# A change to a kernel

A Trainium2 kernel in raw Bass. Each change is traced through the code before it is run; then its result is given, and at the end why.

## The inputs

From the reference program:

~~~python
D_MODEL = 1024
BATCH = 1
SEQ = 256
DEPTH = 1
DA_GROUPS = ((128, 1), (512, 4), (2048, 16))
DA_HEADS = 4
DA_HEAD_DIM = 128
DA_WIDTH = DA_HEADS * DA_HEAD_DIM
DA_BLOCK = 128
GLA_HEADS = 4
GLA_KEY_DIM = D_MODEL // 2
GLA_VALUE_DIM = D_MODEL
GLA_DK = GLA_KEY_DIM // GLA_HEADS
GLA_DV = GLA_VALUE_DIM // GLA_HEADS
GLA_GATE_RANK = 16
GLA_GATE_NORMALIZER = 16.0
GLA_CHUNK = 64
N_EXPERTS = 32
TOP_K = 4
D_FF = D_MODEL
SWIGLU_ALPHA = 1.702
SWIGLU_LIMIT = 7.0
MOE_BLOCK = 128
RMS_EPS = 1e-5
NEG_INF = -1e30
IN_SPLITS = (3 * len(DA_GROUPS) * DA_WIDTH, GLA_KEY_DIM, GLA_KEY_DIM, GLA_VALUE_DIM,
             GLA_VALUE_DIM, GLA_GATE_RANK, 2 * D_MODEL)
IN_WIDTH = sum(IN_SPLITS)
IN_OFFSETS = tuple(sum(IN_SPLITS[:i + 1]) for i in range(len(IN_SPLITS) - 1))
kernel_name = "hybrid_dilated_gla_moe_block"
_drawn_inputs = setup_inputs
def setup_inputs(seed: int = 0) -> dict:
    key = jax.random.key(seed)
    ks = jax.random.split(key, 17)
    f32 = jnp.float32
    def nrm(k, shape, fan_in):
        return jax.random.normal(k, shape, f32) * (fan_in ** -0.5)
    def gain(k, shape):
        return 1.0 + 0.02 * jax.random.normal(k, shape, f32)
    def small(k, shape, scale):
        return scale * jax.random.normal(k, shape, f32)
    return {
        'x': jax.random.normal(ks[0], (BATCH, SEQ, D_MODEL), f32),
        'ln1_w': gain(ks[1], (DEPTH, D_MODEL)),
        'w_in': nrm(ks[2], (DEPTH, D_MODEL, IN_WIDTH), D_MODEL),
        'w_gk2': nrm(ks[3], (DEPTH, GLA_GATE_RANK, GLA_KEY_DIM), GLA_GATE_RANK),
        'b_gk2': small(ks[4], (DEPTH, GLA_KEY_DIM), 0.1),
        'gla_norm_w': gain(ks[5], (DEPTH, GLA_DV)),
        'w_proj_a': nrm(ks[6], (DEPTH, DA_WIDTH, D_MODEL), DA_WIDTH),
        'w_proj_b': nrm(ks[7], (DEPTH, GLA_VALUE_DIM, D_MODEL), GLA_VALUE_DIM),
        'w_out': nrm(ks[8], (DEPTH, D_MODEL, D_MODEL), D_MODEL),
        'ln2_w': gain(ks[9], (DEPTH, D_MODEL)),
        'w_router': nrm(ks[10], (DEPTH, D_MODEL, N_EXPERTS), D_MODEL),
        'b_router': small(ks[11], (DEPTH, N_EXPERTS), 0.01),
        'w_up': nrm(ks[12], (DEPTH, N_EXPERTS, D_MODEL, 2 * D_FF), D_MODEL),
        'b_up': small(ks[13], (DEPTH, N_EXPERTS, 2 * D_FF), 0.02),
        'w_down': nrm(ks[14], (DEPTH, N_EXPERTS, D_FF, D_MODEL), D_FF),
        'b_down': small(ks[15], (DEPTH, N_EXPERTS, D_MODEL), 0.02),
        'lnf_w': gain(ks[16], (D_MODEL,)),
    }
def setup_inputs(seed=0):
    import zlib
    import numpy as np
    out = dict(_drawn_inputs(seed))
    spreads = {}
    factors = {'b_up': 5.306, 'b_down': 6.133, 'lnf_w': 2.859}
    for name, (base, spread) in spreads.items():
        noise = np.random.default_rng([zlib.crc32(name.encode()), seed]).standard_normal(out[name].shape)
        drawn = base * np.exp(spread * noise) if base else spread * noise
        out[name] = __import__('jax').numpy.asarray(drawn.astype(out[name].dtype))
    for name, factor in factors.items():
        out[name] = (out[name] * factor).astype(out[name].dtype)
    return out
~~~

## The kernel

This version passes the check below. Parts that the changes do not touch are left out, as marked.

~~~python
from contextlib import ExitStack
import concourse.bass as bass
from concourse import mybir
ALU = mybir.AluOpType
ACT = mybir.ActivationFunctionType
AX_X = mybir.AxisListType.X
F32 = mybir.dt.float32
F32R = mybir.dt.float32r
BF16 = mybir.dt.bfloat16
I32 = mybir.dt.int32
P = 128
D = 1024
SEQ = 256
TT = SEQ // P
KT = D // P
# ... lines 16 to 21 left out
NCH = SEQ // CH
RANK = 16
E = 32
TOPK = 4
CAP = 64
# ... lines 27 to 31 left out
CHUNK = 4096
RING = 6
QKV_CHUNKS = 3 * NG
C_GQ, C_GK, C_GV, C_GOG, C_MERGE, C_PA, C_PB, C_WO, DENSE = 9, 10, 11, 13, 15, 19, 20, 22, 24
UNITS = 2 * DENSE
PROJ_UNITS = 2 * C_PA
U_PA, U_PB, U_WO = 2 * C_PA, 2 * C_PB, 2 * C_WO
NATURAL = tuple(c for c in range(DENSE) if (c < QKV_CHUNKS and c % 3 == 2) or (c >= C_GV and c != C_PA))
HALF = CHUNK // 2
DENSE_RING = 2
# ... lines 42 to 44 left out
UP_CHUNKS, DOWN_CHUNKS = 4, 2
PER_EXPERT = UP_CHUNKS + DOWN_CHUNKS
PLACES = RING + 2
TURN_CHUNKS = UNROLL * PER_EXPERT
ROUND_CHUNKS = E * PER_EXPERT
MAX_ROUNDS = SEQ // CAP
GLR_COL = 9 * 512 + 6 * 512
NEXT = MAX_ROUNDS * E
assert TURN_CHUNKS % PLACES == 0 and DENSE % DENSE_RING == 0 and DENSE_RING + 1 + SPLITS == RING
S_ATT = 17
S_GLR, S_Z, S_KT, S_GLA, S_OBT = 15, 25, 29, 30, 35
def layer(nc, x, ln1_w, w_in, w_gk2, b_gk2, gla_norm_w, w_proj_a, w_proj_b, w_out,
          ln2_w, w_router, b_router, w_up, b_up, w_down, b_down, lnf_w, out):
    ctx = ExitStack()
    with ctx:
# ... lines 60 to 63 left out
        ring = sb("ring", [P, RING, CHUNK])
        ring_at = nc.sbuf_base - RING * CHUNK * 4
        slot_at = [ring_at + n * CHUNK * 4 for n in range(RING)]
        x_split = nc.alloc_sbuf_tensor_at("x_split", [P, 2, KT, SEQ], F32R, offset=slot_at[DENSE_RING])
        w_split = nc.alloc_sbuf_tensor_at("w_split", [P, SPLITS, 2, HALF], F32R, offset=slot_at[DENSE_RING + 1])
        h_sb = sb("h_sb", [P, TT, D])
        xnT = sb("xnT", [P, KT, SEQ])
        xnT_at = nc.sbuf_base - D * TT * 4
        glr_split = nc.alloc_sbuf_tensor_at("glr_split", [P, 2, KT, RANK], F32R, offset=xnT_at)
# ... lines 73 to 79 stand in the diff
        v_at = at(V0, 3072).rearrange("p (g t c) -> p g t c", g=NG, t=TT)
        xs = at(0, 2048).rearrange("p (t c) -> p t c", t=TT)
        ln1_b = at(V0, D)
        merge = at(MERGE0, 4096).rearrange("p (g j t c) -> p g j t c", g=2, j=2, t=TT)
        t1, t2, t3, t4 = (at(TMP0 + 1024 * i, 1024) for i in range(4))
        k_nat = at(TMP0, 512).rearrange("p (h d) -> p h d", h=NH)
        k_edge = at(TMP0 + 2048, 512).rearrange("p (h t) -> p h t", h=NH)
        q_edge = at(TMP0 + 2560, 512).rearrange("p (h t) -> p h t", h=NH)
        state = at(STATE0, 1024).rearrange("p (h e) -> p h e", h=NH)
        gqT = at(G0, 1024)
        gkT = at(G0 + 1024, 1024)
# ... lines 91 to 97 stand in the diff
        bias_f = arena[0:E, G0:G0 + 3 * D]
        prob = at(T0, 1152).rearrange("p (g c) -> p g c", g=NG)
        probT = at(T0 + 1152, 1152).rearrange("p (g b q) -> p g b q", g=NG, b=3)
        dist = at(T0, 384).bitcast(I32)
        dmod = at(T0 + 384, 384).bitcast(I32)
        pick_i = at(T0 + 768, NEXT).bitcast(I32)
        resets = at(T0, 1024)
        g_o = at(T0, 2048).rearrange("p (t c) -> p t c", t=TT)
        oaT = at(T0 + 2304, 1024).rearrange("p (h t) -> p h t", h=NH)
        attT = at(T0 + 3328, 1024).rearrange("p (a c) -> p a c", a=TT * NH)
# ... lines 108 to 114 stand in the diff
            assert place[0] <= G0
            return at(place[0] - count, count)
        xin = moe(1024).rearrange("p (b k s) -> p b k s", b=2, k=KT)
        glu_c, sig_c, lin_c, act_c, actT = (moe(512) for _ in range(5))
        sel_g = moe(2 * TT * CAP).rearrange("p (t s) -> p t s", t=TT)
        def moe_r(name, shape, count):
            place[0] += count
            assert place[0] <= G0
            return nc.alloc_sbuf_tensor_at(name, shape, F32R, offset=arena_at + 4 * (place[0] - count))
        sel0 = sel_g[:, :, 0:CAP]
        selT = moe_r("selT", [P, 2, SEQ], 2 * SEQ)
        y_split = moe_r("y_split", [P, 2, 512], 1024)
        y_last = nc.alloc_sbuf_tensor_at("y_last", [P, 2, 512], F32R, offset=arena_at + 4 * 2048)
        h_high = nc.alloc_sbuf_tensor_at("h_high", [P, TT, D], F32R, offset=arena_at)
# ... lines 129 to 137 stand in the diff
        ones = sb("ones", [P, P], BF16)
        causal = sb("causal", [P, P], I32)
        slot_no = sb("slot_no", [P, P])
        pick = sb("pick", [P, NEXT])
        vec_r = sb("vec_r", [KT + NH, P])
        vecT = sb("vecT", [P, 2 * KT + NH])
        ln2P = sb("ln2P", [P, KT])
        glr_w = sb("glr_w", [P, KT, RANK])
        glrT = sb("glrT", [RANK, SEQ])
# ... lines 147 to 153 stand in the diff
        ssq4 = sb("ssq4", [P, TT, 3])
        warm = sb("warm", [P, 2])
        slot_no1 = sb("slot_no1", [P, CAP])
        rstd = sb("rstd", [P, 2])
        a_max = sb("a_max", [P, 3])
# ... lines 159 to 178 left out
        sel = sb("sel", [P, TT, CAP], BF16)
        g_slot = sb("g_slot", [P, 2])
        pickL = sb("pickL", [P, UNROLL, CAP], BF16)
        ones64 = sb("ones64", [P, CAP])
        ps = [ctx.enter_context(nc.psum_tensor(f"ps{i}", [P, 512], F32)) for i in range(8)]
        slot_loaded = [sem(f"slot_loaded{i}") for i in range(RING)]
        chunk_in = [sem(f"chunk_in{i}") for i in range(PLACES)]
        chunk_used, half_used = sem("chunk_used"), sem("half_used")
        early_in = [sem(f"early_in{i}") for i in range(6)]
        ln2P_in = sem("ln2P_in")
# ... lines 189 to 198 left out
        w_high_ok, w_low_ok, x_high_ok, x_low_ok = (
            sem(n) for n in ("w_high_ok", "w_low_ok", "x_high_ok", "x_low_ok"))
        proj_done, proj_out, tile_done = sem("proj_done"), sem("proj_out"), sem("tile_done")
        oa_high_ok, oa_low_ok, ob_low_ok, mixed_low_ok = (
            sem(n) for n in ("oa_high_ok", "oa_low_ok", "ob_low_ok", "mixed_low_ok"))
# ... lines 204 to 251 left out
        def half_chunk(u):
            c = u // 2
            tiles = 4 if c == C_PA else KT
            w = ring[:, c % DENSE_RING, :].rearrange("p (k n) -> p k n", k=tiles)
# ... lines 256 to 259 left out
        def split_w(u, part):
            tiles = 4 if u // 2 == C_PA or u // 2 in NATURAL else KT
            return w_split[:, u % SPLITS, part, :].rearrange("p (k n) -> p k n", k=tiles)
        def tiles_done(c):
            return NATURAL.index(c) + 1
        O_BANK = ((5, 2), (6, 7))
# ... lines 266 to 277 stand in the diff
              .then_inc(chunk_in[n % PLACES], 16)
        half_place = xnT[:, :, :].rearrange("p k t -> p (k t)")
        def place_half(n, half):
            return chunk_at[n][:, half * HALF:half * HALF + HALF]
        first_down_at = ((half_place, place_half(0, 0)), (place_half(0, 1), place_half(1, 0)))
        def load_down_half(sp, e, d, half, dst, landed):
# ... lines 284 to 291 stand in the diff
            return (TURN_CHUNKS if last else up_end(u) + DOWN_CHUNKS)
        @block.sync
        def _(sp):
            sp.dma_start(h_sb[:, 0, :], x[0, 0:P, :]).then_inc(x_in[0], 16)
            sp.dma_start(ln1_b, ln1_w.broadcast_to([P, D])).then_inc(ln1_in, 16)
            def small_loads():
                sp.dma_start(vec_r[0:KT, :], ln2_w[0].rearrange("(k p) -> k p", p=P)).then_inc(vec_in, 16)
                sp.dma_start(vec_r[KT:KT + NH, :], b_gk2[0].rearrange("(k p) -> k p", p=P)).then_inc(vec_in, 16)
                sp.dma_start(bias_f[:, 0:2 * D], b_up[0]).then_inc(bias_in, 16)
                sp.dma_start(bias_f[:, 2 * D:3 * D], b_down[0]).then_inc(bias_in, 16)
                sp.dma_start(glr_w[:, :, :],
                             w_in[0].rearrange("(k p) n -> p k n", p=P)[:, :, GLR_COL:GLR_COL + RANK]).then_inc(glr_in, 16)
                sp.dma_start(gk2_sb, w_gk2[0]).then_inc(gk2_in, 16)
# ... lines 305 to 312 stand in the diff
                if c >= DENSE_RING:
                    sp.wait_ge(w_low_ok, 2 * (c - DENSE_RING + 1))
                dst = ring[:, c % DENSE_RING, :].rearrange("p (k n) -> p k n", k=4 if c == C_PA else KT)
                if c == 0:
                    sp.dma_start(dst[:, :, 0:256], dense_src(0)[:, :, 0:256]).then_inc(first_half_in, 16)
                    sp.dma_start(dst[:, :, 256:512], dense_src(0)[:, :, 256:512]).then_inc(slot_loaded[0], 16)
                    continue
                sp.dma_start(dst, dense_src(c)).then_inc(slot_loaded[c % DENSE_RING], 16)
                if c == C_PB + 1:
                    sp.wait_ge(obT_ps, 4)
                    sp.wait_ge(oa_low_ok, 1)
                    load_up(sp, 0, 0, 0)
# ... lines 325 to 342 stand in the diff
                    load_down(sp, e, d, n + d)
            def one_turn(e, base, steps, first=0):
                for u in range(first, steps):
                    up_chunks(e + (u + 1), base, UP_CHUNKS + PER_EXPERT * u)
                    down_chunks(e + u, base, UP_CHUNKS + PER_EXPERT * u + UP_CHUNKS)
# ... lines 348 to 351 left out
            load_down_half(sp, 0, 0, 1, first_down_at[0][1], chunk_in[0])
            sp.wait_ge(chunk_used, 1)
            load_down_half(sp, 0, 1, 0, first_down_at[1][0], early_in[1])
            sp.wait_ge(half_used, 2)
            load_down_half(sp, 0, 1, 1, first_down_at[1][1], chunk_in[1])
            for c in range(UP_CHUNKS):
                sp.wait_ge(half_used, 3 + c)
                load_up_half(sp, 2, c, 0, place_half(2 + c, 0), early_in[2 + c])
                sp.wait_ge(chunk_used, 3 + c)
                load_up_half(sp, 2, c, 1, place_half(2 + c, 1), chunk_in[2 + c])
            down_chunks(1, 0, 3 * UP_CHUNKS + DOWN_CHUNKS)
            sp.wait_ge(chunk_used, 2 * UP_CHUNKS + DOWN_CHUNKS)
# ... lines 364 to 369 left out
            with sp.If(rounds > 1):
                with sp.Fori(1, rounds) as r:
                    up_chunks(0, r * ROUND_CHUNKS - PLACES, PLACES - DOWN_CHUNKS)
# ... lines 373 to 378 left out
            sp.wait_ge(chunk_used, last_turn * TURN_CHUNKS + (end - PLACES + 1))
            load_down(sp, E - 1, 0, end)
            sp.wait_ge(chunk_used, last_turn * TURN_CHUNKS + (end + 1 - PLACES + 1))
            rows = w_down[0, E - 1, 512:1024, :].rearrange("(p s) n -> p s n", s=4)
            dst = chunk_at[PLACES - 1].rearrange("p (s n) -> p s n", s=4)
            sp.dma_start(dst[:, 0:3, :], rows[:, 0:3, :]).then_inc(chunk_in[PLACES - 1], 16)
            sp.dma_start(dst[:, 3, :], rows[:, 3, :]).then_inc(last_part_in, 16)
        @block.gpsimd
        def _(pool):
            pool.memset(ident[:, :], 0.0).then_inc(ident_ok, 1)
            pool.wait_ge(ident_ok, 1)
            pool.affine_select(out=ident[:, :], in_=ident[:, :], compare_op=ALU.not_equal, fill=1.0, base=0,
                               pattern=[[-1, P]], channel_multiplier=1).then_inc(ident_ok, 1)
            pool.iota(dist[:, 0:P], [[-1, P]], base=0, channel_multiplier=1).then_inc(dist_ok, 1)
            pool.iota(dist[:, P:384], [[-1, SEQ]], base=P, channel_multiplier=1).then_inc(dist_ok, 1)
            pool.iota(pick_i, [[-1, NEXT]], base=2 * NEXT, channel_multiplier=1).then_inc(dist_ok, 1)
            pool.iota(slot_no[:, :], [[0, 2], [1, CAP]], base=0, channel_multiplier=0,
# ... lines 396 to 403 left out
            pool.affine_select(out=before[:, :], in_=before[:, :], compare_op=ALU.is_gt, fill=0.0, base=0,
                               pattern=[[1, P]], channel_multiplier=-1).then_inc(const_ok, 1)
            pool.affine_select(out=causal[:, :], in_=causal[:, :], compare_op=ALU.is_ge, fill=0, base=0,
                               pattern=[[1, P]], channel_multiplier=-1).then_inc(const_ok, 1)
            pool.memset(decay[:, :, :, :], 1.0).then_inc(const_ok, 1)
            pool.iota(slot_no1[:, :], [[1, CAP]], base=1, channel_multiplier=0,
# ... lines 410 to 412 left out
            for g in range(NG):
                for cols, base, n in ((slice(0, P), 0, P), (slice(P, 384), P, SEQ)):
                    m = masks[:, g, cols]
                    pool.affine_select(out=m, in_=m, compare_op=ALU.is_ge, fill=NEG, base=base,
# ... lines 417 to 419 left out
            pool.affine_select(out=m, in_=m, compare_op=ALU.is_ge, fill=NEG, base=GROUPS[0][0] - P,
                               pattern=[[1, SEQ]], channel_multiplier=-1).then_inc(mask_ok, 1)
# ... lines 422 to 431 left out
        def _(act):
            act.dma_start(h_sb[:, 1, :], x[0, P:SEQ, :]).then_inc(x_in[1], 16)
# ... lines 434 to 436 left out
            act.activation(xs[:, 1, :], h_sb[:, 1, :], ACT.Square, accum_out=ssq[:, 1:2]).then_inc(sq1_ok, 1)
            act.wait_ge(ssq_ok, 1)
            act.activation(rstd[:, 0:1], ssq[:, 0:1], ACT.Sqrt, bias=epsc[:, 0:1], scale=1.0 / D).then_inc(root_ok, 1)
            act.wait_ge(sq1_ok, 1)
            act.activation(rstd[:, 1:2], ssq[:, 1:2], ACT.Sqrt, bias=epsc[:, 0:1], scale=1.0 / D).then_inc(root_ok, 1)
            def w_high(u):
                c = u // 2
                if u == 1 or u % 2 == 0:
                    act.wait_ge(slot_loaded[c % DENSE_RING], 16 * (c // DENSE_RING + 1))
                if u >= SPLITS:
                    act.wait_ge(proj_done, u - SPLITS + 1)
                act.activation(split_w(u, 0), half_chunk(u), ACT.Copy).then_inc(w_high_ok, 1)
            for n in range(4):
                t, j = n // 2, n % 2
                if n == 2:
                    act.wait_ge(first_half_in, 16)
                    act.activation(split_w(0, 0)[:, :, 0:P], half_chunk(0)[:, :, 0:P], ACT.Copy).then_inc(w_part_ok, 1)
                act.wait_ge(xT_ps, n + 1)
                part = (slice(4 * j, 4 * j + 4), slice(t * P, t * P + P))
                act.activation(x_split[:, 0, part[0], part[1]], ps[2 + n][:, :].rearrange("p (k t) -> p k t", k=4),
                               ACT.Copy).then_inc(x_high_ok, 1)
            act.activation(split_w(0, 0)[:, :, P:2 * P], half_chunk(0)[:, :, P:2 * P], ACT.Copy).then_inc(w_high_ok, 1)
            for u in range(1, SPLITS):
                w_high(u)
            def projection_out(u):
                c, s = u // 2, u % 2
                if c in NATURAL:
                    if s == 0:
                        return
                    for t in range(TT):
# ... lines 467 to 474 left out
                        if c < QKV_CHUNKS:
                            dst = v_at[:, c // 3, t, :]
                        else:
                            first = C_GV if c < C_GOG else C_GOG
                            dst = (gv if c < C_GOG else gog)[:, t, (c - first) * 512:(c - first) * 512 + 512]
                        act.activation(dst, ps[t][:, :], ACT.Copy).then_inc(proj_out, 1)
# ... lines 481 to 483 left out
                if c < QKV_CHUNKS and c % 3 < 2:
                    dst = qkT[:, c % 3, c // 3, 2 * s:2 * s + 2, :]
                else:
                    if u == 2 * C_GQ:
                        act.wait_ge(pick_ok, 1)
                    dst = (gqT if c == C_GQ else gkT)[:, s * 512:s * 512 + 512]
# ... lines 490 to 492 left out
                act.activation(dst, src, ACT.Copy).then_inc(proj_out, 1)
            def mix_high(j):
                for t in range(TT):
                    act.wait_ge(mixT_ps, TT * j + TT)
                    act.activation(mixed_high[:, 4 * j:4 * j + 4, t * P:t * P + P],
                                   ps[MIX_BANK[j][t]][:, :].rearrange("p (k t) -> p k t", k=4), ACT.Copy)\
# ... lines 499 to 504 left out
            def probT_out(h):
                act.wait_ge(at_pT_ps, h + 1)
                flat = probT.rearrange("p g b q -> p (g b q)")
                act.activation(flat[:, 0:512], ps[6][:, :], ACT.Copy).then_inc(at_pT, 1)
                act.activation(flat[:, 512:1024], ps[7][:, :], ACT.Copy).then_inc(at_pT, 1)
                act.activation(flat[:, 1024:1152], ps[2][:, 256:384], ACT.Copy).then_inc(at_pT, 1)
# ... lines 511 to 521 left out
            def k_nat_out():
                act.wait_ge(kT_ps, 1)
                act.activation(k_nat, ps[6][:, :].rearrange("p (h d) -> p h d", h=NH), ACT.Copy).then_inc(kn_ok, 1)
            def o_evac(t):
# ... lines 526 to 528 left out
                for half in range(2):
                    act.activation(g_o[:, t, half * 512:half * 512 + 512], ps[O_BANK[t][half]][:, :], ACT.Copy)\
                       .then_inc(o_out, 1)
            for u in range(UNITS):
# ... lines 533 to 548 left out
                if u == S_GLR:
                    act.wait_ge(glr_ps, 1)
                    act.activation(glrT[:, :], ps[5][0:RANK, 0:SEQ], ACT.Copy).then_inc(glr_ok, 1)
# ... lines 552 to 560 left out
                if u == S_GLA + 1:
                    o_evac(0)
                    o_evac(1)
                if u == S_GLA + 3:
                    act.wait_ge(o_ssq, 1)
# ... lines 566 to 571 stand in the diff
                                       ps[bank][:, :].rearrange("p (k t) -> p k t", k=2), ACT.Copy).then_inc(obT_ok, 1)
                if u == S_OBT - 1:
                    act.wait_ge(o_norm, TT * NH)
                    act.activation(oa_split[:, 0, :, :], oaT[:, :, :], ACT.Copy).then_inc(oa_high_ok, 1)
            act.activation(warm[:, 0:1], epsc[:, 0:1], ACT.Sqrt).then_inc(warmed, 1)
            def squares(n):
                t, first, cols = SHARE[n]
                act.wait_ge(h2_ok, n + 1)
                act.activation(at(TMP0 + t * D + first, cols), h_sb[:, t, first:first + cols], ACT.Square,
# ... lines 581 to 584 left out
            act.activation(rstd[:, 0:1], ssq[:, 0:1], ACT.Sqrt, bias=epsc[:, 0:1], scale=1.0 / D).then_inc(h2_root, 1)
            squares(3)
            squares(4)
            act.wait_ge(ssq4_ok, 5)
            act.wait_ge(part_ok, 1)
# ... lines 590 to 597 stand in the diff
            act.wait_ge(lg_shift, 1)
            act.activation(gate[:, :, :], gate[:, :, :], ACT.Exp).then_inc(lg_exp, 1)
            act.activation(warm[:, 1:2], epsc[:, 0:1], ACT.Sigmoid).then_inc(warmed, 1)
            for t in range(TT):
                act.wait_ge(res_ok[t], 1)
                act.activation(xs2p[:, 1, t, :], xres[t], ACT.Copy).then_inc(mid_ok, 1)
            for t in range(TT):
                act.wait_ge(low_ok[t], 1)
            act.dma_start(lnf, lnf_w.rearrange("(a n) -> a n", a=1).broadcast_to([P, D])).then_inc(lnf_in, 16)
            act.wait_ge(turns_ok, 1)
            last_turn = act.value_load(turns_i[0:1, 0:1], min_val=TURNS - 1, max_val=TURNS * MAX_ROUNDS - 1)
            def one_hot_out(n1, par, bank=5):
                act.wait_ge(selT_ps, n1)
                act.wait_ge(selT_ok, n1)
                act.activation(selT_f[:, :], ps[bank][:, 0:SEQ], ACT.Copy, accum_out=g_slot[:, par:par + 1])\
# ... lines 613 to 616 left out
            def expert_act(i, u):
# ... lines 618 to 620 left out
                act.activation(actT, ps[2][:, :], ACT.Copy).then_inc(actT_ok, 1)
                sigmoid(at_n(2))
                one_hot_out(at_n(1), u % 2)
                act.wait_ge(chunk_used, i * TURN_CHUNKS + down_end(u, False))
                act.wait_ge(selT_out, at_n(1))
                act.activation(y_split[:, 0, :], ps[3][:, :], ACT.Copy, scale=g_slot[:, u % 2:u % 2 + 1])\
# ... lines 627 to 636 left out
            act.activation(actT, ps[2][:, :], ACT.Copy).then_inc(actT_ok, 1)
            act.wait_ge(xin_ps, n_last(4))
            act.wait_ge(scat_ok, last_turn * (4 * UNROLL) + 4 * (UNROLL - 2))
            act.activation(ident_r[:, :], ident[:, :], ACT.Copy).then_inc(ident_r_ok, 1)
            for q in range(4):
                cols = slice((q % 2) * 512, (q % 2) * 512 + 512)
                act.activation(h_high[:, q // 2, cols], h_sb[:, q // 2, cols], ACT.Copy).then_inc(h_high_ok, 1)
# ... lines 644 to 646 left out
            act.activation(act_last, ps[2][:, :], ACT.Copy).then_inc(actT_ok, 1)
            one_hot_out(n_last(4), 1, 0)
            act.activation(warm[:, 0:1], epsc[:, 0:1], ACT.Sqrt).then_inc(root_warm, 1)
            act.wait_ge(chunk_used, last_turn * TURN_CHUNKS + down_end(UNROLL - 2, False))
            act.wait_ge(selT_out, n_last(3))
            act.activation(y_split[:, 0, :], ps[3][:, :], ACT.Copy, scale=g_slot[:, 0:1]).then_inc(y_out, 1)
            act.wait_ge(chunk_used, last_turn * TURN_CHUNKS + down_end(UNROLL - 1, True))
            act.wait_ge(selT_out, n_last(4))
            act.activation(y_last[:, 0, :], ps[1][:, :], ACT.Copy, scale=g_slot[:, 1:2]).then_inc(y_out, 1)
            def last_square(q, piece):
                act.wait_ge(sum_ps, q + 1)
                act.activation(at(piece * 512, 512), ps[SUM_BANK[q]][:, :], ACT.Square,
                               accum_out=ssq4[:, q // 2, q % 2:q % 2 + 1]).then_inc(last_sq, 1)
            def last_square_root(t):
                act.wait_ge(last_ssq, t + 1)
                act.activation(rstd[:, t:t + 1], ssq[:, t:t + 1], ACT.Sqrt, bias=epsc[:, 0:1], scale=1.0 / D)\
# ... lines 663 to 672 left out
            for q in range(4):
                cols = slice((q % 2) * 512, (q % 2) * 512 + 512)
                act.wait_ge(out_ok, q + 1)
                act.dma_start(out_v[:, q // 2, cols], h_sb[:, q // 2, cols]).then_inc(stored, 16)
            act.wait_ge(stored, 16 * 4)
        @block.vector
        def _(dve):
# ... lines 680 to 686 left out
            dve.tensor_tensor_reduce(xs[:, 0, :], h_sb[:, 0, :], h_sb[:, 0, :], 1.0, 0.0, ALU.mult, ALU.add,
# ... lines 688 to 699 left out
            def w_low(u):
                dve.wait_ge(w_high_ok, u + 1)
                dve.tensor_tensor(split_w(u, 1), half_chunk(u), split_w(u, 0).bitcast(F32), ALU.subtract)\
                   .then_inc(w_low_ok, 1)
# ... lines 704 to 711 left out
            def prepare(u):
# ... lines 713 to 719 left out
                if u == 3:
                    dve.wait_ge(vecT_ps, 1)
                    dve.tensor_copy(vecT[:, KT:2 * KT + NH], ps[6][:, 0:KT + NH]).then_inc(vecT_ok, 1)
# ... lines 723 to 743 left out
            def share_T(n):
                t, first, cols = SHARE[n]
                at_col = 256 if n == 4 else 0
# ... lines 747 to 808 left out
            def attention_out(h):
                dve.wait_ge(at_o_ps, h + 1)
                dve.tensor_copy(oaT[:, h, :], ps[2][:, 0:SEQ]).then_inc(at_o, 1)
# ... lines 812 to 853 left out
            for u in range(UNITS):
# ... lines 855 to 932 left out
                if u == S_OBT - 1:
                    dve.wait_ge(oa_high_ok, 1)
                    dve.tensor_tensor(oa_split[:, 1, :, :], oaT[:, :, :], oa_split[:, 0, :, :].bitcast(F32),
                                      ALU.subtract).then_inc(oa_low_ok, 1)
# ... lines 937 to 955 left out
            def gathered(par):
                dve.tensor_tensor(xin[:, par, :, :], ps[4][:, :].rearrange("p (k s) -> p k s", k=KT),
                                  ln2P[:, :].unsqueeze(2).broadcast_to([P, KT, CAP]), ALU.mult).then_inc(xin_ok, 1)
# ... lines 959 to 974 left out
            dve.tensor_scalar(ssq[:, 1:2], ssq[:, 1:2], 1.0 / D, EPS, ALU.mult, ALU.add).then_inc(part_ok, 1)
# ... lines 976 to 989 left out
            def choose_gated(n):
                for t in range(TT):
                    dve.tensor_scalar(sel_g[:, t, :], slot_no[:, :], slots[:, t, bass.ds(n, 1)],
                                      gates[:, t, bass.ds(n, 1)], ALU.is_equal, ALU.mult).then_inc(sel_g_ok, 1)
            def one_hot_T(n1, par):
                dve.wait_ge(selT_out, n1)
                dve.tensor_scalar(selT[:, par, :], selT_f, 0.0, None, ALU.is_gt).then_inc(selT_ok, 1)
            choose_slots(1)
            dve.wait_ge(ln2P_in, 16)
            for half, ready in enumerate((xin_half_ps, xin_ps)):
                tiles, count = slice(half * 2, 2 + half * 6), 2 + half * 4
                dve.wait_ge(ready, 1)
                dve.tensor_tensor(xin[:, 0, tiles, :],
                                  ps[(4, 2)[half]][:, 0:count * CAP].rearrange("p (k s) -> p k s", k=count),
                                  ln2P[:, tiles].unsqueeze(2).broadcast_to([P, count, CAP]), ALU.mult)\
                   .then_inc((xin_half_ok, xin_ok)[half], 1)
            for t in range(TT):
                dve.wait_ge(hi_ok, t + 1)
                dve.tensor_tensor(xres[t], xs2[:, t, :], xs2p[:, 0, t, :], ALU.subtract).then_inc(res_ok[t], 1)
            for t in range(TT):
                dve.wait_ge(mid_ok, t + 1)
                dve.tensor_tensor(xs2p[:, 2, t, :], xres[t], xs2p[:, 1, t, :], ALU.subtract).then_inc(low_ok[t], 1)
# ... lines 1012 to 1050 left out
            def expert_dve(i, u):
# ... lines 1052 to 1056 left out
                dve.wait_ge(chunk_used, i * TURN_CHUNKS + up_end(u))
# ... lines 1058 to 1070 left out
            dve.wait_ge(chunk_used, UP_CHUNKS)
# ... lines 1072 to 1086 left out
            dve.wait_ge(chunk_used, last_turn * TURN_CHUNKS + up_end(UNROLL - 2))
# ... lines 1088 to 1100 left out
            def scaled(q):
                cols = slice((q % 2) * 512, (q % 2) * 512 + 512)
                dve.wait_ge(sum_ps, q + 1)
                dve.tensor_tensor(h_sb[:, q // 2, cols], ps[SUM_BANK[q]][:, :], lnf[:, cols], ALU.mult).then_inc(scaled_ok, 1)
# ... lines 1105 to 1130 left out
        def _(pe):
            def mm(dst, lhsT, rhs, start, stop):
                return pe.matmul(dst, lhsT, rhs, start=start, stop=stop, skip_group_check=True)
# ... lines 1134 to 1153 left out
            def first_projection():
                pe.wait_ge(x_high_ok, 4)
                pe.wait_ge(w_part_ok, 1)
                for a, b in ((0, 0), (0, 1), (1, 0)):
                    if b:
                        pe.wait_ge(x_low_ok, 4)
                    if a:
                        pe.wait_ge(w_low_ok, 1)
# ... lines 1162 to 1168 left out
            def projection(u):
                c = u // 2
                pe.wait_ge(w_low_ok, u + 1)
# ... lines 1172 to 1186 left out
                for m in range(2):
                    dst = ps[u % 2][:, m * SEQ:m * SEQ + SEQ]
# ... lines 1189 to 1192 left out
            def branch_a(u):
                pe.wait_ge(w_low_ok, u + 1)
                if u == U_PA:
                    pe.wait_ge(oa_low_ok, 1)
# ... lines 1197 to 1205 left out
            def branch_b(u):
                pe.wait_ge(w_low_ok, u + 1)
                pe.wait_ge(ob_low_ok, 4)
                j, last = (u - U_PB) // 2, (u - U_PB) % 2
# ... lines 1210 to 1225 left out
            def mixers_out(u, t, first=0, cols=512):
                pe.wait_ge(w_low_ok, u + 1)
# ... lines 1228 to 1244 left out
            def at_transposes(h):
# ... lines 1246 to 1248 left out
                for n in range(3 * NG):
                    dst = (ps[6][:, n * P:n * P + P] if n < 4 else ps[7][:, (n - 4) * P:(n - 3) * P] if n < 8
# ... lines 1251 to 1273 left out
            def gla_within(t, done):
                for h in range(NH):
                    ins = mm(o_bank(t, h), attT[:, NH * t + h, :], gv[:, t, h * DV:h * DV + DV], h % 2 == 0, done)
                return ins
            def gla_update():
                for h in range(NH):
                    ins = mm(ps[3 + h // 2][:, (h % 2) * DV:(h % 2) * DV + DV], k_nat[:, h, :],
                             gv[:, 0, h * DV:h * DV + DV], True, True)
                ins.then_inc(upd_ps, 1)
            def gla_across():
                for h in range(NH):
                    ins = mm(o_bank(1, h), q_edge[:, h, :], state[:, h, :], False, True)
                ins.then_inc(o_ps, 1)
            first_projection()
            for u in range(PROJ_UNITS):
                if u:
                    projection(u)
                if u == 1:
                    pe.wait_ge(vec_in, 32)
                    nv = KT + NH
# ... lines 1294 to 1304 left out
                if u == S_GLR:
                    pe.wait_ge(glr_split_ok, 1)
                    for k in range(KT):
                        ins = product(ps[5][0:RANK, 0:SEQ], [glr_split[:, i, k, :] for i in range(2)],
                                      [x_split[:, i, k, :] for i in range(2)], k == 0, k == KT - 1)
                    ins.then_inc(glr_ps, 1)
                if u == S_Z:
                    pe.wait_ge(glr_ok, 1)
                    pe.wait_ge(gk2_in, 16)
                    for h in range(NH):
                        ins = mm(ps[3 + h // 2][:, (h % 2) * SEQ:(h % 2) * SEQ + SEQ], gk2_sb[:, h * DK:h * DK + DK],
# ... lines 1316 to 1342 left out
            def h_transposed(n):
                pe.wait_ge(h2_ok, n + 1)
                t, first, cols = SHARE[n]
                at_col = 256 if n == 4 else 0
                for m in range(cols // P):
                    ins = pe.transpose(ps[B_BANK[min(n, 3)]][:, at_col + m * P:at_col + m * P + P],
                                       h_sb[:, t, first + m * P:first + m * P + P], ident[:, :])
                ins.then_inc(x2T_ps, 1)
            def logits(n):
                pe.wait_ge(x2T_ok, n + 1)
                t, first, cols = SHARE[n]
                for k in range(first // P, (first + cols) // P):
                    ins = mm(ps[6][:, t * E:t * E + E], xnT[:, k, t * P:t * P + P], router_w[:, k, :],
                             k == 0 and t == 0, k == KT - 1)
# ... lines 1357 to 1361 left out
            def half_bank(bank, half):
                return ps[bank][half * CAP:half * CAP + CAP, :]
            def bias(bank, n, first):
                for half in range(2):
                    mm(half_bank(bank, half), pickL[:, n, :],
                       bias_p[:, first + half * 512:first + half * 512 + 512], True, False)
            def up_bias(m):
                bias(0, m % UNROLL, 0)
                bias(1, m % UNROLL, D)
            def keep_warm(count):
                for _ in range(count):
# ... lines 1373 to 1381 stand in the diff
                ins = mixers_out(u, 0)
                if (u - U_WO) % 2:
                    ins.then_inc(tile_done, 1)
                if u == U_WO:
                    mix_transposed(1)
# ... lines 1387 to 1403 left out
            mm(ps[3][:, 0:E], before[:, :], taken_b[:, 0, :], True, True).then_inc(count_ps, 1)
# ... lines 1405 to 1412 left out
            bias(FIRST_BANK[1], 0, D)
            pe.wait_ge(taken_ok, 2)
            mm(ps[3][:, E:2 * E], before[:, :], taken_b[:, 1, :], True, False)
            mm(ps[3][:, E:2 * E], ones[:, :], taken_b[:, 0, :], False, True).then_inc(count_ps, 1)
            first_gather(0, range(6, KT))
# ... lines 1418 to 1421 left out
            def gather():
                for k in range(KT):
                    for n in range(PIECES * TT):
                        ins = mm(ps[4][:, k * CAP:k * CAP + CAP], xs2p[:, n // TT, n % TT, k * P:k * P + P],
# ... lines 1426 to 1432 left out
            def scatter(n4, par, t):
                if t:
                    pe.wait_ge(scat_ok, n4 + 2)
                for piece in range(2):
                    for half in range(2):
                        rows = slice(half * CAP, half * CAP + CAP)
                        ins = mm(ps[6 + half][:, :], selT[rows, par, t * P:t * P + P], y_split[rows, piece, :],
                                 piece == 0, piece == 1)
                        if piece == 1:
# ... lines 1442 to 1447 stand in the diff
                    for half in range(2):
                        col = (2 * s + side) * D + half * 512
                        ins = mm(half_bank(banks[side], half), xin[:, m % 2, 2 * c + s, :], w[:, col:col + 512],
                                 False, last_of_all)
                return ins
            def first_up():
                for c in range(UP_CHUNKS):
                    chunk_landed(0, c)
                    if c == 1:
                        for t in range(TT):
                            ins = mm(ps[3][:, 2 * E:3 * E], ones[:, :], taken_b[:, t, :], t == 0, t == 1)
# ... lines 1459 to 1461 left out
                    if c == 0:
                        first_gather(1, range(6, KT)).then_inc(xin_ps, 1)
                    up_part(0, 0, c, c, 1, FIRST_BANK, c == UP_CHUNKS - 1).then_inc(chunk_used, 1)
                    if c == UP_CHUNKS - 2:
                        pe.wait_ge(sel_ok, TT)
# ... lines 1467 to 1476 stand in the diff
                    if c < half_signals:
                        ins.then_inc(half_used, 1)
                    up_part(i, m, first + c, c, 1, (0, 1), c == UP_CHUNKS - 1).then_inc(chunk_used, 1)
                    if between is not None:
                        between(c)
            def first_down():
                hidden = actT.rearrange("p (k s) -> p k s", k=4)
                bias(3, 0, 2 * D)
                pe.wait_ge(actT_ok, 1)
                for d in range(DOWN_CHUNKS):
                    pe.wait_ge(early_in[d], 16)
                    chunk_landed(0, 2 * UP_CHUNKS + d)
                    for k in range(4):
                        w = first_down_at[d][k // 2]
                        for half in range(2):
                            col = (k % 2) * D + half * 512
                            ins = mm(half_bank(3, half), hidden[:, k, d * CAP:d * CAP + CAP], w[:, col:col + 512],
                                     False, d == 1 and k == 3)
                    ins.then_inc(chunk_used, 1)
            def down(i, u, last, bank=3, source=None, between=None):
                first = down_end(u, last) - DOWN_CHUNKS
                hidden = (actT if source is None else source).rearrange("p (k s) -> p k s", k=4)
# ... lines 1499 to 1505 stand in the diff
                            pe.wait_ge(last_part_in, 16)
                        for half in range(2):
                            ins = mm(half_bank(bank, half), hidden[:, k, d * CAP:d * CAP + CAP],
                                     w[:, k * D + half * 512:k * D + half * 512 + 512], False, d == 1 and k == 3)
                    ins.then_inc(chunk_used, 1)
                    if between is not None:
                        between(d)
# ... lines 1513 to 1518 left out
            def h_kept(q):
                pe.wait_ge(h_low_ok, q + 1)
                t, cols = q // 2, slice((q % 2) * 512, (q % 2) * 512 + 512)
                mm(ps[SUM_BANK[q]][:, :], ident_r[:, :], h_high[:, t, cols], True, False)
                mm(ps[SUM_BANK[q]][:, :], ident_r[:, :], h_low[:, t, cols], False, False)
            def share_kept(par, y, piece, t):
                for half in range(2):
                    rows = slice(half * CAP, half * CAP + CAP)
                    ins = mm(ps[SUM_BANK[2 * t + half]][:, :], selT[rows, par, t * P:t * P + P], y[rows, piece, :],
# ... lines 1528 to 1530 left out
            def expert_pe(i, u, first=False, halves_landed=False):
                def at_n(k):
                    return i * UNROLL + (u + k)
                def first_between(c):
                    if c == 0:
                        act_transposed(at_n(1))
                if not first:
                    act_transposed(at_n(1))
# ... lines 1539 to 1548 stand in the diff
                pe.wait_ge(sel_ok, i * (TT * UNROLL) + TT * (u + 2))
                gather()
                one_hot_transposed(i * (TT * UNROLL) + TT * (u + 1))
                scatter(i * (4 * UNROLL) + 4 * u, (u + 1) % 2, 1)
                if first:
# ... lines 1554 to 1558 left out
            for u in range(UNROLL):
                expert_pe(0, u, first=u == 0, halves_landed=u == 1)
            last_turn = pe.value_load(turns_i[0:1, 0:1], min_val=TURNS - 1, max_val=TURNS * MAX_ROUNDS - 1)
            with pe.Fori(1, last_turn) as i:
                for u in range(UNROLL):
                    expert_pe(i, u)
            for u in range(UNROLL - 2):
                expert_pe(last_turn, u)
# ... lines 1567 to 1576 stand in the diff
            pe.wait_ge(scat_ok, last_turn * (4 * UNROLL) + 4 * (UNROLL - 2))
            pe.wait_ge(selT_ok, n_last(3))
            pe.wait_ge(ident_r_ok, 1)
            up(last_turn, UNROLL - 1, up_end(UNROLL - 2) - UP_CHUNKS, between=h_between)
            pe.wait_ge(actT_ok, n_last(3))
# ... lines 1582 to 1592 left out
            down(last_turn, UNROLL - 2, False, between=down_between)
# ... lines 1594 to 1606 left out
_INS = ["x", "ln1_w", "w_in", "w_gk2", "b_gk2", "gla_norm_w", "w_proj_a", "w_proj_b", "w_out",
        "ln2_w", "w_router", "b_router", "w_up", "b_up", "w_down", "b_down", "lnf_w"]
def kernel(**inputs):
# ... lines 1610 to 1619 left out
    out = nc.dram_tensor("out_dram", (1, SEQ, D), _mybir.dt.float32, kind="ExternalOutput").ap()
# ... lines 1621 to 1623 left out
~~~

## The check

Each version is built for the chip and then run in the instruction-level simulator with its race detector on. The run must end, and the outputs must be finite and agree with the reference within bounds. A version can fail by a data race, a semaphore race, a deadlock, NaN or inf, wrong values, a read of memory that it has not written, or a refusal by the build. The simulator fills memory that was never written with NaN and refuses most reads of bytes that still belong to an earlier tile. The race detector takes semaphore waits and drains, with what follows from them, as order. Queue order serves between TensorE's matmuls and transposes, except in the row-tile case below; on another engine it does not order a compute instruction's write after an earlier compute instruction's read, whatever the distance. It also counts as data races, when nothing orders them, two engines on one PSUM bank and 32-partition quadrant, reads included; two matmuls from different row tiles of one tiling mode into one bank and quadrant; and two Pool instructions in which different Q7 cores both read or both write the same 16 partitions, the cores being counted from each operand's start partition. A wait on an engine's compute instruction covers its earlier compute instructions. Most reads of SBUF or PSUM bytes last written under another tensor's name are refused, padding included.

## Change 1, to the kernel above

~~~diff
--- before.py
+++ after.py
@@ -73,7 +73,7 @@
         arena = sb("arena", [P, 19712])
         arena_at = nc.sbuf_base - 19712 * 4
         QK0, V0, MERGE0, TMP0, STATE0 = 0, 6144, 0, 4096, 8192
-        G0, T0 = 9216, 15360
+        G0, T0, M0 = 9216, 15360, 17408
         def at(offset, count):
             return arena[:, offset:offset + count]
         qkT = at(QK0, 6144).rearrange("p (w g h t) -> p w g h t", w=2, g=NG, h=NH)
@@ -91,7 +91,7 @@
         gv = at(G0 + 2048, 2048).rearrange("p (t c) -> p t c", t=TT)
         gog = at(G0 + 4096, 2048).rearrange("p (t c) -> p t c", t=TT)
         oa_split = nc.alloc_sbuf_tensor_at("oa_split", [P, 2, NH, SEQ], F32R, offset=arena_at + 4 * (TMP0 + 2048))
-        ob_high = nc.alloc_sbuf_tensor_at("ob_high", [P, KT, SEQ], F32R, offset=arena_at + 4 * (G0 + 4096))
+        ob_high = nc.alloc_sbuf_tensor_at("ob_high", [P, KT, SEQ], F32R, offset=arena_at + 4 * M0)
         ob_low = nc.alloc_sbuf_tensor_at("ob_low", [P, KT, SEQ], F32R, offset=arena_at + 4 * TMP0)
         mixed_high = nc.alloc_sbuf_tensor_at("mixed_high", [P, KT, SEQ], F32R, offset=arena_at + 4 * (MERGE0 + 2048))
         mixed_low = nc.alloc_sbuf_tensor_at("mixed_low", [P, KT, SEQ], F32R, offset=arena_at + 4 * MERGE0)
@@ -108,7 +108,7 @@
         gk2_sb = arena[0:RANK, T0 + 3328:T0 + 3328 + 512]
         xs2p = at(0, 3072).bitcast(BF16).rearrange("p (n t c) -> p n t c", n=PIECES, t=TT)
         xs2 = at(TMP0, 2048).rearrange("p (t c) -> p t c", t=TT)
-        xres = [at(TMP0 + 2048, D), at(G0 + 4096, D)]
+        xres = [at(TMP0 + 2048, D), at(M0, D)]
         place = [3072]
         def moe(count):
             place[0] += count
@@ -129,9 +129,9 @@
         h_low = nc.alloc_sbuf_tensor_at("h_low", [P, TT, D], F32R, offset=xnT_at)
         ident_r = moe_r("ident_r", [P, P], P)
         act_last = moe(512)
-        slots = at(G0 + 5120, TT * NEXT).rearrange("p (t n) -> p t n", t=TT)
-        gates = at(G0 + 5440, TT * NEXT).rearrange("p (t n) -> p t n", t=TT)
-        selT_f = at(G0 + 5760, SEQ)
+        slots = at(M0 + 1024, TT * NEXT).rearrange("p (t n) -> p t n", t=TT)
+        gates = at(M0 + 1344, TT * NEXT).rearrange("p (t n) -> p t n", t=TT)
+        selT_f = at(M0 + 1664, SEQ)
         masks = sb("masks", [P, NG, 384], BF16)
         ident = sb("ident", [P, P])
         before = sb("before", [P, P], BF16)
@@ -147,7 +147,7 @@
         router_w = sb("router_w", [P, KT, E])
         router_b = sb("router_b", [P, E])
         gla_w = sb("gla_w", [P, DV])
-        lnf = at(G0 + 4096, 1024)
+        lnf = at(M0, 1024)
         bias_p = sb("bias_p", [P, 3 * D], BF16)
         epsc = sb("epsc", [P, 1])
         ssq = sb("ssq", [P, 2])
@@ -266,12 +266,17 @@
         SHARE = ((0, 0, 512), (1, 0, 512), (0, 512, 512), (1, 512, 256), (1, 768, 256))
         MIX_BANK, FIRST_BANK = ((6, 7), (2, 3)), (5, 7)
         A_BANK, B_BANK, WO_BANK = (6, 7, 0, 1), (2, 3, 4, 5), (6, 7, 0, 1, 7)
-        chunk_at = [at(T0, CHUNK), at(G0, CHUNK), ring[:, 2, :], ring[:, 0, :], ring[:, 1, :], ring[:, 3, :],
-                    ring[:, 4, :], ring[:, 5, :]]
+        chunk_at = [at(G0, CHUNK), at(G0 + CHUNK, CHUNK)] + [ring[:, n, :] for n in range(6)]
+        pair_at = [at(G0, 2 * CHUNK)] + [ring[:, 2 * n:2 * n + 2, :].rearrange("p a n -> p (a n)") for n in range(3)]
+        ODD_LANDED = {1: 2, 3: 3, 5: 3, 7: 2}
+        def load_up_pair(sp, e, c, n):
+            rows = w_up[0, bass.ds(e, 1), c * 512:c * 512 + 512, :]
+            sp.dma_start(pair_at[n % PLACES // 2], rows.rearrange("e (p s) n -> p (e s n)", s=4))\
+              .then_inc(chunk_in[n % PLACES], 16)
         def load_up(sp, e, c, n):
-            rows = w_up[0, bass.ds(e, 1), c * 256:c * 256 + 256, :]
-            sp.dma_start(chunk_at[n % PLACES], rows.rearrange("e (p s) n -> p (e s n)", s=2))\
-              .then_inc(chunk_in[n % PLACES], 16)
+            rows = w_up[0, e, c // 2 * 512:c // 2 * 512 + 512, :].rearrange("(p s) n -> p s n", s=4)
+            sp.dma_start(chunk_at[n].rearrange("p (s n) -> p s n", s=2), rows[:, 2 * (c % 2):2 * (c % 2) + 2, :])\
+              .then_inc(chunk_in[n], 16)
         def load_down(sp, e, d, n):
             rows = w_down[0, bass.ds(e, 1), d * 512:d * 512 + 512, :]
             sp.dma_start(chunk_at[n % PLACES], rows.rearrange("e (p s) n -> p (e s n)", s=4))\
@@ -284,8 +289,8 @@
             rows = w_down[0, e, d * 512:d * 512 + 512, :].rearrange("(p s) n -> p s n", s=4)
             sp.dma_start(dst.rearrange("p (s n) -> p s n", s=2), rows[:, 2 * half:2 * half + 2, :]).then_inc(landed, 16)
         def load_up_half(sp, e, c, half, dst, landed):
-            rows = w_up[0, e, c * 256:c * 256 + 256, :].rearrange("(p s) n -> p s n", s=2)
-            sp.dma_start(dst, rows[:, half, :]).then_inc(landed, 16)
+            rows = w_up[0, e, c // 2 * 512:c // 2 * 512 + 512, :].rearrange("(p s) n -> p s n", s=4)
+            sp.dma_start(dst, rows[:, 2 * (c % 2) + half, :]).then_inc(landed, 16)
         def up_end(u):
             return UP_CHUNKS + PER_EXPERT * u + UP_CHUNKS
         def down_end(u, last):
@@ -305,8 +310,8 @@
                 sp.dma_start(router_w[:, :, :], w_router[0].rearrange("(k p) n -> p k n", p=P)).then_inc(router_in, 16)
                 sp.dma_start(router_b[:, :], b_router.broadcast_to([P, E])).then_inc(router_in, 16)
                 sp.dma_start(gla_w[:, :], gla_norm_w.broadcast_to([P, DV])).then_inc(glaw_in, 16)
-                sp.dma_start(ln2P[:, :].rearrange("p (c s) -> p c s", s=2),
-                             ln2_w[0].rearrange("(c p s) -> p c s", p=P, s=2)).then_inc(ln2P_in, 16)
+                sp.dma_start(ln2P[:, :].rearrange("p (c s) -> p c s", s=4),
+                             ln2_w[0].rearrange("(c p s) -> p c s", p=P, s=4)).then_inc(ln2P_in, 16)
             for c in range(DENSE):
                 if c == DENSE_RING:
                     small_loads()
@@ -325,18 +330,18 @@
                     load_up(sp, 0, 1, 1)
                 if c == C_WO:
                     sp.wait_ge(proj_done, PROJ_UNITS)
-                    load_up(sp, 0, 2, 2)
+                    load_up(sp, 1, 0, 4)
             sp.wait_ge(w_low_ok, 2 * (DENSE - DENSE_RING + 1))
+            load_up(sp, 0, 2, 2)
+            sp.wait_ge(w_low_ok, 2 * (DENSE - DENSE_RING + 2))
             load_up(sp, 0, 3, 3)
-            sp.wait_ge(w_low_ok, 2 * (DENSE - DENSE_RING + 2))
-            load_up(sp, 1, 0, UP_CHUNKS)
             for n in range(SPLITS):
                 sp.wait_ge(proj_done, UNITS - SPLITS + n + 1)
-                load_up(sp, 1, 1 + n, UP_CHUNKS + 1 + n)
+                load_up(sp, 1, 1 + n, 5 + n)
             def up_chunks(e, base, n):
-                for c in range(UP_CHUNKS):
-                    sp.wait_ge(chunk_used, base + (n + c - PLACES + 1))
-                    load_up(sp, e, c, n + c)
+                for c in range(UP_CHUNKS // 2):
+                    sp.wait_ge(chunk_used, base + (n + 2 * c + 1 - PLACES + 1))
+                    load_up_pair(sp, e, c, n + 2 * c)
             def down_chunks(e, base, n):
                 for d in range(DOWN_CHUNKS):
                     sp.wait_ge(chunk_used, base + (n + d - PLACES + 1))
@@ -566,6 +571,7 @@
                     act.activation(g_rstd[:, :], g_ssq[:, :], ACT.Sqrt, bias=epsc[:, 0:1], scale=1.0 / DV)\
                        .then_inc(o_root, 1)
                 if u == S_OBT:
+                    act.wait_ge(oa_low_ok, 1)
                     for j, bank in enumerate((3, 4, 5, 2)):
                         act.wait_ge(obT_ps, j + 1)
                         act.activation(ob_high[:, 2 * j:2 * j + 2, :],
@@ -590,8 +596,8 @@
             act.activation(rstd[:, 1:2], ssq4[:, 1, 2:3], ACT.Sqrt, bias=ssq[:, 1:2], scale=1.0 / D).then_inc(h2_root, 1)
             for t in range(TT):
                 act.wait_ge(h2_rstd, t + 1)
-                act.activation(xs2[:, t, :].rearrange("q (c s p) -> q c s p", c=4, s=2),
-                               h_sb[:, t, :].rearrange("q (c p s) -> q c s p", c=4, s=2), ACT.Copy,
+                act.activation(xs2[:, t, :].rearrange("q (c s p) -> q c s p", c=2, s=4),
+                               h_sb[:, t, :].rearrange("q (c p s) -> q c s p", c=2, s=4), ACT.Copy,
                                scale=rstd[:, t:t + 1]).then_inc(xs2_ok, 1)
                 act.wait_ge(xs2_ok, t + 1)
                 act.activation(xs2p[:, 0, t, :], xs2[:, t, :], ACT.Copy).then_inc(hi_ok, 1)
@@ -1373,9 +1379,9 @@
                     mm(ps[0][:, :], ones[:, :], bias_p[:, 0:512], True, True)
             def first_gather(t, tiles):
                 for k in tiles:
-                    first = (k // 2) * 2 * P + k % 2
+                    first = (k // 4) * 4 * P + k % 4
                     at_col = (k if k < 2 else k - 2) * CAP
-                    ins = mm(ps[4 if k < 2 else 2][:, at_col:at_col + CAP], h_sb[:, t, first:first + 2 * P - 1:2],
+                    ins = mm(ps[4 if k < 2 else 2][:, at_col:at_col + CAP], h_sb[:, t, first:first + 4 * P - 3:4],
                              sel0[:, t, :], t == 0 and k in (0, 2), t == 1)
                 return ins
             for u in range(U_WO, UNITS - 1):
@@ -1442,6 +1448,8 @@
                             ins.then_inc(scat_ps, 1)
             def chunk_landed(i, n):
                 pe.wait_ge(chunk_in[n % PLACES], i * (16 * TURN_CHUNKS // PLACES) + 16 * (n // PLACES + 1))
+            def odd_landed(i, n):
+                pe.wait_ge(chunk_in[n % PLACES], i * 16 + 16 * ODD_LANDED[n % PLACES])
             def up_part(i, m, n, c, s, banks, last_of_all):
                 w = chunk_at[n % PLACES]
                 for side in range(2):
@@ -1467,10 +1475,11 @@
                         for t in range(TT):
                             pe.wait_ge(low_ok[t], 1)
                         gather()
-            def up(i, m, first, half_signals=0, halves_landed=False, between=None):
+            def up(i, m, first, half_signals=0, halves_landed=False, between=None, by_chunk=False):
                 up_bias(m)
                 for c in range(UP_CHUNKS):
-                    chunk_landed(i, first + c)
+                    if by_chunk or c % 2 == 0:
+                        chunk_landed(i, first + c)
                     if halves_landed:
                         pe.wait_ge(early_in[2 + c], 16)
                     ins = up_part(i, m, first + c, c, 0, (0, 1), False)
@@ -1499,7 +1508,10 @@
                 bias(bank, u, 2 * D)
                 pe.wait_ge(actT_ok, i * UNROLL + (u + 1))
                 for d in range(DOWN_CHUNKS):
-                    chunk_landed(i, first + d)
+                    if d:
+                        odd_landed(i, first + d)
+                    else:
+                        chunk_landed(i, first)
                     w = chunk_at[(first + d) % PLACES]
                     for k in range(4):
                         if last and d == 1 and k == 3:
@@ -1539,10 +1551,10 @@
                 pe.wait_ge(xin_ok, at_n(2))
                 pe.wait_ge(pick_ok, at_n(3))
                 if first:
-                    up(i, u + 1, up_end(u) - UP_CHUNKS, half_signals=2, between=first_between)
+                    up(i, u + 1, up_end(u) - UP_CHUNKS, half_signals=2, between=first_between, by_chunk=True)
                     pe.wait_ge(turns_ok, 1)
                 else:
-                    up(i, u + 1, up_end(u) - UP_CHUNKS, halves_landed=halves_landed)
+                    up(i, u + 1, up_end(u) - UP_CHUNKS, halves_landed=halves_landed, by_chunk=halves_landed)
                 pe.wait_ge(y_ok, at_n(1))
                 pe.wait_ge(selT_ok, at_n(1))
                 scatter(i * (4 * UNROLL) + 4 * u, (u + 1) % 2, 0)
@@ -1567,10 +1579,9 @@
             def n_last(k):
                 return last_turn * UNROLL + k
             def h_between(c):
-                if c:
-                    h_kept(c - 1)
-                if c == UP_CHUNKS - 1:
-                    h_kept(c)
+                if c == 1:
+                    for q in range(4):
+                        h_kept(q)
             act_transposed(n_last(3))
             pe.wait_ge(xin_ok, n_last(4))
             pe.wait_ge(pick_ok, n_last(5))
~~~

### Trace

1. The hunks, in order.
- M0=17408 is added. `ob_high`, `xres[1]`, `slots`, `gates`, `selT_f` and `lnf` move from G0+4096 to M0.
- `chunk_at` is reordered: places 0 and 1 are arena G0..G0+8192, places 2..7 are ring 0..5. `pair_at`, `ODD_LANDED` and `load_up_pair` are new.
- `load_up`, `load_up_half`, `ln2P`, `xs2` and `first_gather` change from s=2 to s=4.
- The early loads are reordered, and `up_chunks` loads pairs.
- ACT gains a wait on `oa_low_ok` at S_OBT.
- `up` waits on even chunks only, unless by_chunk. `down` uses `odd_landed` for d=1.
- `h_between` issues all four `h_kept` at c==1.

2. M0 aliasing. `ob_high` covers 17408..19456, over oaT (17664..18688) and part of attT (18688..19712). Can it overwrite oaT while it is read? ACT reads oaT and increments `oa_high_ok`; DVE waits on that, reads oaT and increments `oa_low_ok`; the new `act.wait_ge(oa_low_ok, 1)` follows. ACT posts its part at u=34 and waits at u=35, so the printed lines make no cycle. attT is read by the GLA matmuls, whose result feeds the `g_o` that the transposes behind `obT_ps` read. The later arena names keep their old offsets relative to `ob_high`, and the highest, `selT_f`, ends at 19328 of 19712.

3. Places 0 and 1 are 9216..17408: gqT, gkT, gv, gog and g_o. Both loads follow `sp.wait_ge(obT_ps, 4)`. The transposes read g_o after normalisation and gating, and the old `ob_high` replaced gog behind `obT_ps` too. How gog is read is on left-out lines; the printed dependence runs through g_o.

4. The other first loads. Place 4 is ring 2 (x_split), loaded after `proj_done` 38, when the projections are over. Place 2 is ring 0, after `w_low_ok` 46, when chunk 22 has been split. Place 3 is ring 1, after 48. Places 5..7 are rings 3..5, which are w_split 0..2, after `proj_done` 46, 47 and 48; units 45, 46 and 47 use splits 0, 1 and 2. Each is freed by its own wait.

5. Row mapping. Does every operand take the same permutation? For k=2c+s the new load gives row (k//4)*512+4p+k%4. `ln2P` with s=4 has column k equal to that row. `xs2` stores c=2, s=4 in order k. `first_gather` starts at (k//4)*512+k%4 with step 4 and takes 128 elements, the last start 515 ending at 1023. In a pair, rows s=0,1 fill the first chunk and s=2,3 the second. All agree.

6. Pair loading. `up_chunks` starts at n=4+6u, always even. The wait is for n+2c+1-PLACES+1, which frees the later of the two old chunks. Pair 16,17 waits for 10, which also covers the split first down (chunks 8 and 9 in places 0 and 1). In the round change n=6 and base r*192-8, so the first pair waits for exactly r*192-8. PE's even wait covers both halves, since one DMA writes both.

7. Even counts. Every even chunk still raises its semaphore once: 0,2,4,6 singly, 8 by the half load, 10 and 12 by half loads, 14 by a down, 16 and 18 by pairs. `chunk_landed` for even n therefore still fits. By_chunk in up1 waits for chunks 5 and 7 at 16. Halves_landed in up2 waits for 11 and 13 at 32, which chunks 3+11 and 5+13 give.

8. Odd counts. The factor `i * 16` means one odd down per place per turn, so UNROLL is 4 and TURN_CHUNKS 24 (24/8=3 visits). Down u uses 8+6u and 9+6u, so the odd ones are 9, 15, 21 and 27, in places 1, 7, 5 and 3.
- Place 1: chunk 1, then 9, so 2.
- Place 7: chunk 7, then 15, so 2.
- Place 5: chunks 5, 13, 21, so 3.
- Place 3: chunks 3, 11, 27, so 3.
Middle turn i adds i to each, because odd up chunks such as 17, 19 and 23 now raise nothing. The table fits all regular downs.

9. The last down does not sit at 26,27. Does the table fit it? `down_end(u, True)` returns TURN_CHUNKS=24, so `first` is 22 and d=1 uses chunk 23, place 7. SP's tail agrees: `dst = chunk_at[PLACES - 1]`, with rows 0:3 on `chunk_in[PLACES - 1]` and row 3 on `last_part_in`. With L=last_turn, `chunk_in[7]` has had chunk 7 once and chunk 15 in turns 0..L, so it stands at 16*(L+2) before this load; the load takes it to 16*(L+3).
`odd_landed(L, 23)` waits for L*16+16*2 = 16*(L+2). Down u=1 of the last turn already met that value, on chunk 15. The wait thus passes without the final DMA. The old `chunk_landed` asked for L*48+48, the third visit.

10. Can another wait cover it? Chunk 22 waits on `chunk_in[6]`, a different DMA; the Trainium skill's DMA page says two DMAs through the same engine or queue are not ordered, and only the full completion count tells that data landed. `last_part_in` is waited only at k==3, after k=0,1,2 have read place 7, and it belongs to another DMA. SP's `chunk_used` wait orders the DMA after the old reads of chunk 15 only. So the PE reads of `w[:, k * D ...]` for k=0..2 stand unordered against the DMA write into ring 5. The value waited for was already reached and observed earlier, so this is no contest between increments on that wait.

11. `h_between`. At c==1 PE now waits for `h_low_ok` 4 before chunks 18 and 19 of that up. If DVE formed h_low only after `chunk_used` reached up_end(UNROLL-2)=20, this would hang. The lines that place h_low in DVE's queue are left out, so this stays open; ACT's `h_high` is printed before its part for the last expert and needs no chunk of that up.

12. Weighing. Moves, permutation and pair waits hold on the printed lines. The final chunk 23 has an odd wait one increment too low on every schedule and for any number of rounds. A hang from step 11 is only possible. The forecast is a data race between the last down load into place 7 and the matmuls that read it.

Verdict before the run: it fails with a data race (chance of passing: 6 in 100).

### Result

The version failed with a data race.

~~~text
RaceCondition: Single-core race (core 0)
READ(ring) without proper synchronization with prior op WRITE(ring) that updates chunk_in7 to 160, but this READ only waited on chunk_in7 >= 144. The prior op is SDMA packets on HWDGE queue of SP (qSPDynamicHW) engines 0,1,2,3,4,5,6,7,8,9,10,11,12,13,14,15 (#176 on engine 0).
Prior Instruction I-607 :  SP DMACopy wait:S[chunk_used]>=R[SP_tmp_604] out=[dt.float32@ring_set+20480:[[24576, 128], [1, 3072]]] in=[dt.float32@in_w_down_dram_set+33030144:[[4096, 128], [1, 3072]]] queue=qSPDynamicHW mode=Copy oob_is_err=True cce_op=AluOpType.bypass single_packet=False ant_dge_precooked=True  update:S[chunk_in7]+=16
Current Instruction I-5852 :  PE Matmult wait:S[chunk_in7]>=R[PE_tmp_5580] out=[dt.float32@ps1_set:[[512, 64], [1, 512]]] in=[dt.float32@ring_set+20480:[[24576, 128], [1, 512]], dt.float32@arena_set+8640:[[19712, 128], [1, 64]]] start_tensor_calc=False stop_tensor_calc=False tile_size=(128, 64) tile_position=(0, 0) 
~~~

## Trying a fix

Step 9 found this fault. With `last_turn` 7, PE's wait for chunk 23 is 16*(7+2), the message's 144, while the prior SP DMA takes `chunk_in7` to 160, 16*(7+3). The last down needs one more count than `ODD_LANDED[7]` gives.

~~~diff
--- before.py
+++ after.py
@@ -1449,6 +1449,6 @@
             def chunk_landed(i, n):
                 pe.wait_ge(chunk_in[n % PLACES], i * (16 * TURN_CHUNKS // PLACES) + 16 * (n // PLACES + 1))
-            def odd_landed(i, n):
-                pe.wait_ge(chunk_in[n % PLACES], i * 16 + 16 * ODD_LANDED[n % PLACES])
+            def odd_landed(i, n, extra):
+                pe.wait_ge(chunk_in[n % PLACES], i * 16 + 16 * (ODD_LANDED[n % PLACES] + extra))
             def up_part(i, m, n, c, s, banks, last_of_all):
                 w = chunk_at[n % PLACES]
@@ -1510,5 +1510,5 @@
                 for d in range(DOWN_CHUNKS):
                     if d:
-                        odd_landed(i, first + d)
+                        odd_landed(i, first + d, 1 if last else 0)
                     else:
                         chunk_landed(i, first)
~~~

The last down now waits for 16*(L+3), which only the final load into place 7 reaches, for any number of rounds; `last_part_in` still covers row 3. Regular downs keep their counts, and 16*(L+3) is posted, so no new hang follows. The message's matmul writes `ps1` and carries the last down's wait, so PE seems to have passed `h_between`. What remains is a second fault in the left-out closing lines. Chance of passing: 90 in 100.

The patched version passed the check.

The run confirms that the last down needed one more count than the table gives, and that `h_between` ends in the simulator, at which the forecast could only guess; the patched version was not run on a chip. The patch cures the fault: `1 if last else 0` lengthens the one deficient wait and leaves the other downs' waits alone. It gives up nothing of the pair loading. The printed code shows no other place to mend.

## Why change 1 failed

The deciding rule is from the Trainium skill's DMA page: only a DMA's full completion increment tells that its data has landed. Before the change, `chunk_landed` protected these lines: it asked for one increment per visit to the place, the last load's included. On a chip PE could multiply stale or partly landed weights; that was not run.

The trace in hindsight. The forecast was right. Step 9 decided it: "The wait thus passes without the final DMA". Step 10 rightly excluded `last_part_in`.

These deciding steps hold on a recount: step 8, with the odd downs 9, 15, 21 and 27 in places 1, 7, 5 and 3 and their counts 2, 2, 3 and 3; step 4, with the waits for `w_low_ok` 46 and 48; and step 6, with the wait for 10 before pair 16,17.

Step 11 rested on left-out lines. The patched version keeps that `h_between` and ends, so the possible hang is settled for the simulator. Step 3 also left the reading of gog to left-out lines; the patched version keeps that placement and the check accepts it.

To carry over. When several loads are merged so that some chunks stop raising their semaphore, recount every remaining wait on it, with the tail's special case separately: here the last down sits at a different place in the turn than the table of counts assumed.
